# A change to a kernel

A Trainium2 kernel in Tile for eight cores. Each change is traced through the code before it is run; then its result is given, and at the end why.

## The inputs

From the reference program:

~~~python
D_MODEL = 1024
BATCH = 1
SEQ = 512
DEPTH = 1
DEC_BATCH = 1
DEC_SEQ = 512
PAST_LEN = 128
HEAD_DIM = 64
MIX_WIDTH = D_MODEL
A_WIDTH = MIX_WIDTH // 2
B_WIDTH = MIX_WIDTH - A_WIDTH
A_HEADS = A_WIDTH // HEAD_DIM
A_KV_HEADS = A_HEADS // 4
A_GROUP = A_HEADS // A_KV_HEADS
B_HEADS = B_WIDTH // HEAD_DIM
Q_BLOCK = 128
GRID_W = 64
WIN_ROWS = 8
WIN_COLS = 16
ROPE_THETA = 10000.0
ROPE_AXIS_DIM = HEAD_DIM // 2
D_FF = 4 * D_MODEL
EPS = 1e-6
IN_COLS = A_WIDTH + 2 * A_KV_HEADS * HEAD_DIM + 3 * B_WIDTH
kernel_name = "hybrid_gqa_axialrope_natten_encoder"
_drawn_inputs = setup_float32
def setup_float32(seed: int = 0) -> dict:
    key = jax.random.key(0)
    ks = jax.random.split(key, 16)
    f32 = jnp.float32
    def gain(k, shape):
        return (1.0 + 0.02 * jax.random.normal(k, shape)).astype(f32)
    def weight(k, shape, fan_in):
        return (jax.random.normal(k, shape) * fan_in ** -0.5).astype(f32)
    return {
        "x_prompt": jax.random.normal(ks[0], (BATCH, SEQ, D_MODEL), f32),
        "x_sample": jax.random.normal(ks[1], (DEC_BATCH, DEC_SEQ, D_MODEL), f32),
        "norm_attn_g": gain(ks[2], (DEPTH, D_MODEL)),
        "w_in": weight(ks[3], (DEPTH, D_MODEL, IN_COLS), D_MODEL),
        "q_norm_g": gain(ks[4], (DEPTH, HEAD_DIM)),
        "k_norm_g": gain(ks[5], (DEPTH, HEAD_DIM)),
        "nat_rel_bias": (0.1 * jax.random.normal(ks[6], (DEPTH, B_HEADS, 2 * WIN_ROWS - 1, 2 * WIN_COLS - 1))).astype(f32),
        "out_norm_a_g": gain(ks[7], (DEPTH, A_WIDTH)),
        "out_norm_b_g": gain(ks[8], (DEPTH, B_WIDTH)),
        "w_out": weight(ks[9], (DEPTH, MIX_WIDTH, D_MODEL), MIX_WIDTH),
        "norm_mlp_g": gain(ks[10], (DEPTH, D_MODEL)),
        "w_up": weight(ks[11], (DEPTH, D_MODEL, D_FF), D_MODEL),
        "w_down": weight(ks[12], (DEPTH, D_FF, D_MODEL), D_FF),
        "final_norm_g": gain(ks[13], (D_MODEL,)),
    }
def setup_float32(seed=0):
    import zlib
    import numpy as np
    out = dict(_drawn_inputs(seed))
    spreads = {}
    factors = {'q_norm_g': 5.538,
     'k_norm_g': 4.674,
     'out_norm_a_g': 5.317,
     'out_norm_b_g': 5.513,
     'norm_mlp_g': 3.856,
     'final_norm_g': 2.729}
    for name, (base, spread) in spreads.items():
        noise = np.random.default_rng([zlib.crc32(name.encode()), seed]).standard_normal(out[name].shape)
        drawn = base * np.exp(spread * noise) if base else spread * noise
        out[name] = __import__('jax').numpy.asarray(drawn.astype(out[name].dtype))
    for name, factor in factors.items():
        out[name] = (out[name] * factor).astype(out[name].dtype)
    return out
def setup_inputs():
    return {k: jnp.asarray(v).astype(jnp.bfloat16) for k, v in setup_float32(0).items()}
~~~

## The kernel

This version passes the check below.

~~~python
from contextlib import ExitStack
import numpy as np
import concourse.bass as bass
from concourse import mybir
BF = mybir.dt.bfloat16
FH = mybir.dt.float16
F32 = mybir.dt.float32
ACTF = mybir.ActivationFunctionType
OP = mybir.AluOpType
AX = mybir.AxisListType
EPS = 1e-6
BIG = 1e30
GROUPS = [list(range(8))]
def input_shard_spec():
    eight = ("core_a", "core_b", "hbm")
    return {
        "nat_rel_bias": (None, eight, None, None),
        "w_up": (None, None, eight),
        "w_down": (None, eight, None),
    }
def _tables():
    p = np.arange(128)
    pos = np.zeros((128, 4, 2))
    for j in range(4):
        n = j * 128 + p
        pos[:, j, 0] = (n % 64) // 8
        pos[:, j, 1] = (n // 64) * 8 + n % 8
    fr = 10000.0 ** (-np.arange(16, dtype=np.float32) / 16)
    ang = pos[:, :, :, None] * fr
    cos = np.concatenate([np.cos(ang)] * 2, axis=2).reshape(128, 4, 64)
    sin = np.concatenate([-np.sin(ang), np.sin(ang)], axis=2).reshape(128, 4, 64)
    ident = np.eye(128)
    rev = ident[::-1]
    same = (p[:, None] // 4 == p[None, :] // 4) / 1024
    q = 127 - p
    qc = (q // 64) * 8 + q % 8
    delta = np.arange(32)[None, :] - qc[:, None] - 8
    ok = (delta >= -8) & (delta <= 7)
    mask = np.where(ok, 0.0, -1.0)[:, None, :].repeat(8, axis=1).reshape(128, 256)
    a = np.concatenate([ident, cos.reshape(128, 256), sin.reshape(128, 256), mask, rev, same], axis=1)
    return np.ascontiguousarray(a.astype(np.float16))
def kernel(tc, ins, outs):
    nc = tc.nc
    T, V, S, G, SP = nc.tensor, nc.vector, nc.scalar, nc.gpsimd, nc.sync
    consts = nc.inline_tensor(_tables(), name="consts")
    relpad = nc.dram_tensor("relpad", [1, 512], BF)
    relexp = nc.dram_tensor("relexp", [16, 15, 32], BF)
    zeros = nc.inline_tensor(np.zeros((1, 64), np.uint16), name="zeros")[:, :].bitcast(BF)
    with (tc.sbuf_pool(name="sb", bufs=1) as sb, tc.sbuf_pool(name="wk", bufs=2) as wk,
          tc.psum_pool(name="ps", bufs=4) as psp):
        def ps(shape, dt=F32, tag="mm"):
            return psp.tile(shape, dt, tag=tag, name="ps_" + tag)
        def t(shape, dt, name):
            return sb.tile(shape, dt, name=name)
        hT = [t([128, 8, 8, 64], BF, f"hT{s}") for s in range(2)]
        rsT = t([8, 2, 128], F32, "rsT")
        xgT = [t([128, 8, 8, 64], BF, f"xgT{s}") for s in range(2)]
        Y = [t([128, 2, 4, 64], BF, f"Y{s}") for s in range(2)]
        pieces = (((0, 2), (2, 2)), ((0, 1), (1, 1), (2, 1), (3, 1)))
        mo = [[t([128, 8, 256], BF, f"mo{s}{h}") for h in range(2)] for s in range(2)]
        go = [[t([128, 8, 256], BF, f"go{s}{h}") for h in range(2)] for s in range(2)]
        def rows(s, i):
            b, n = pieces[s][i]
            return b // 2, slice(b % 2 * 64, b % 2 * 64 + 64 * n)
        cst = t([128, 256 * 3 + 128 * 3], FH, "cst")
        gin_b = t([128, 8], BF, "gin_b")
        graw = t([128, 2, 64], BF, "graw")
        x = t([128, 1024], BF, "x")
        w = t([128, 8, 3, 2, 64], BF, "w")
        trev = t([128, 8, 32], BF, "trev")
        wo = t([128, 8, 1024], BF, "wo")
        wu = t([128, 8, 512], BF, "wu")
        wd = t([128, 4, 1024], BF, "wd")
        go_b = t([128, 8], BF, "go_b")
        gm_b = t([128, 8], BF, "gm_b")
        gf = t([128, 256], BF, "gf")
        win = ins["w_in"][0].rearrange("(p kb) c -> p kb c", kb=8)
        SP.dma_start(out=cst[:], in_=consts[:, :])
        G.dma_start(out=graw[:, 0], in_=bass.AP(ins["q_norm_g"], 0, [[0, 128], [1, 64]]))
        G.dma_start(out=graw[:, 1], in_=bass.AP(ins["k_norm_g"], 0, [[0, 128], [1, 64]]))
        G.dma_start(out=gin_b[:], in_=ins["norm_attn_g"].rearrange("o (p kb) -> p (o kb)", kb=8))
        pid = nc.partition_id()
        for s, nm in ((0, "x_prompt"), (1, "x_sample")):
            src = ins[nm].rearrange("o (r c) f -> (o r) c f", r=8)[:, bass.ds(pid * 8, 8), :]
            (S if s else SP).dma_start(out=x[s * 64:(s + 1) * 64, :], in_=src)
        S.preload_act_table_set("natural_log_exp_and_others")
        def load_w(cols):
            for m, b, lo, width in cols:
                idx = pid // 4 if width == 128 else pid
                SP.dma_start(out=w[:, :, m, b, :], in_=win[:, :, lo:lo + width][:, :, bass.ds(idx * 64, 64)])
        load_w(((0, 0, 0, 512), (1, 0, 512, 128), (0, 1, 768, 512), (1, 1, 1280, 512)))
        G.dma_start(out=relpad[:, 0:8], in_=zeros[:, 0:8])
        G.dma_start(out=relpad[:, 473:512], in_=zeros[:, 0:39])
        G.dma_start(out=relpad[:, 8:473], in_=ins["nat_rel_bias"].rearrange("o h a b -> (o h) (a b)"))
        def late_loads(after):
            for tile, src in ((wo[:, 0:4, :], ins["w_out"][0, 0:512, :].rearrange("(r dh) o -> r dh o", dh=4)),
                              (wo[:, 4:8, :], ins["w_out"][0, 512:1024, :].rearrange("(r dh) o -> r dh o", dh=4)),
                              (wu[:], ins["w_up"][0].rearrange("(kb p) c -> p kb c", p=128)),
                              (wd[:], ins["w_down"][0].rearrange("(kb p) c -> p kb c", p=128))):
                G.tensor_copy(out=tile[0:1, 0, 0:1], in_=after)
                SP.dma_start(out=tile, in_=src)
            for m, nm in ((0, "out_norm_a_g"), (1, "out_norm_b_g")):
                G.dma_start(out=go_b[:, m * 4:m * 4 + 4], in_=ins[nm].rearrange("o (r dh) -> r (o dh)", dh=4))
            G.dma_start(out=gm_b[:], in_=ins["norm_mlp_g"].rearrange("o (kb p) -> p (o kb)", p=128), allow_slow_non_contiguous=True)
            G.dma_start(out=gf[:], in_=bass.AP(ins["final_norm_g"], 0, [[0, 32], [256, 4], [1, 256]]))
        gqk = t([128, 2, 2, 2, 16], BF, "gqk")
        def const_tile(val, name):
            c = t([128, 1], F32, name)
            V.memset(c[:], val)
            return c
        eps = const_tile(EPS, "eps")
        zero = const_tile(0.0, "zero")
        ones = t([128, 128], BF, "ones")
        V.memset(ones[:], 1.0 / 512)
        warm = t([128, 512], BF, "warm")
        V.memset(warm[:], 0.0)
        identb = t([128, 128], BF, "identb")
        identh = cst[:, 0:128]
        identf = t([128, 128], F32, "identf")
        cosc = cst[:, 128:384].rearrange("p (j d) -> p j d", j=4)
        sinc = cst[:, 384:640].rearrange("p (j d) -> p j d", j=4)
        revb = t([128, 128], BF, "revb")
        same = t([128, 128], F32, "same")
        mask = t([128, 256], F32, "mask")
        tabC = t([128, 4, 2, 64], FH, "tabC")
        tabS = t([128, 4, 2, 64], FH, "tabS")
        kz = [[t([128, 512], FH, f"kz{m}{s}") for s in range(2)] for m in range(2)]
        bias_e = t([128, 2, 2, 8, 8], BF, "bias_e")
        def rstd(out, ss, scale=1.0, r_=None):
            S.activation(out, ss, ACTF.Ln, bias=eps[r_ or slice(0, ss.shape[0])], scale=scale)
            S.activation(out, out, ACTF.Exp, bias=zero[r_ or slice(0, ss.shape[0])], scale=-0.5)
        cc_ctx = tc.collective(replica_groups=GROUPS, sems=27,
                               shared_outs=[a[:] for a in hT + [rsT] + xgT + Y + mo[0] + mo[1] + go[0] + go[1]])
        with cc_ctx as cc:
            sems = iter(cc.sems)
            def send(out, in_, **kw):
                sem = next(sems)
                inc = cc.remote_dma_broadcast_einops(out, in_, remote_sem=sem, **kw)
                cc.wait_inc(sem, inc, acquire=[out])
            junk = t([128, 1024], BF, "junk")
            ss0 = t([128, 1], F32, "ss0")
            rs0 = t([128, 1], F32, "rs0")
            rsmine = t([1, 2, 2, 64], F32, "rsmine")
            hmine = t([128, 8, 2, 64], BF, "hmine")
            wf = t([128, 8, 3, 2, 64], FH, "wf")
            bias_s = t([128, 8, 32], BF, "bias_s")
            ginq = t([128, 8], BF, "ginq")
            E = mybir.EngineType
            order = ExitStack()
            order.enter_context(tc.manual_schedule(engines={E.PE, E.DVE, E.Activation, E.SP, E.Pool}))
            if True:
                V.tensor_copy(out=identb[:], in_=identh)
                V.tensor_copy(out=identf[:], in_=identh)
                def warmup(n):
                    wps = ps([128, 512])
                    for _ in range(n):
                        T.matmul(wps[:], lhsT=warm[:, 0:128], rhs=warm[:], start=True, stop=True)
                def fold(cols):
                    for m, b in cols:
                        src = w[:, :, m, b, :]
                        g_ = ginq if (m, b) == (0, 1) else gin_b
                        if m < 2 and b == 0:
                            for h in range(2):
                                V.tensor_tensor(out=wf[:, :, m, 0, h * 32:h * 32 + 32].rearrange("p k (a f) -> p k a f", a=2),
                                                in0=src.rearrange("p k (a h f) -> p k h a f", a=2, h=2)[:, :, h],
                                                in1=g_[:].unsqueeze(2).unsqueeze(3).to_broadcast([128, 8, 2, 16]), op=OP.mult)
                        else:
                            (G if m == 2 else V).tensor_tensor(out=wf[:, :, m, b, :], in0=src, in1=g_[:].unsqueeze(2).to_broadcast([128, 8, 64]), op=OP.mult)
                V.tensor_scalar(ginq[:], gin_b[:], 0.125, None, OP.mult)
                warmup(8)
                tps = ps([128, 8, 128], BF, "ax")
                for kb in range(8):
                    T.transpose(tps[:, kb, :], x[:, kb::8], identb[:])
                for kh in range(2):
                    o_ = hmine[:, kh * 4:kh * 4 + 4].rearrange("p k s t -> p (k s t)")
                    i_ = tps[:, kh * 4:kh * 4 + 4, :].rearrange("p k t -> p (k t)")
                    if kh:
                        S.copy(o_, i_)
                    else:
                        V.tensor_copy(out=o_, in_=i_)
                S.activation(junk[:], x[:], ACTF.Square, accum_out=ss0[:])
                for kh in range(2):
                    send(hT[0][:, kh * 4:kh * 4 + 4], hmine[:, kh * 4:kh * 4 + 4, 0, :], repeat="R p k t -> S p k R t")
                rstd(rs0[:], ss0[:], 1.0 / 1024)
                fold(((0, 0), (1, 0), (0, 1), (1, 1)))
                warmup(6)
                rps = ps([1, 128], F32, "ax")
                T.matmul(rps[:], lhsT=rs0[:], rhs=identf[:], start=True, stop=True)
                V.tensor_copy(out=rsmine[:], in_=rps[:].rearrange("p (s t) -> p s t", s=2).unsqueeze(2).to_broadcast([1, 2, 2, 64]))
                V.tensor_copy(out=w[0:1, 0, 2, :, 0:1], in_=rsmine[:, :, 0, 0:1])
                load_w(((2, 0, 640, 128), (2, 1, 1792, 512)))
                send(rsT[:], rsmine[:].rearrange("p s d t -> p s (d t)"), repeat="R p s t -> S (R p) s t")
                for kh in range(2):
                    send(hT[1][:, kh * 4:kh * 4 + 4], hmine[:, kh * 4:kh * 4 + 4, 1, :], repeat="R p k t -> S p k R t")
                G.dma_start(out=relexp[:, :, :], in_=bass.AP(relpad, 0, [[1, 16], [31, 15], [1, 32]]))
                for m in range(2):
                    for s in range(2):
                        G.memset(kz[m][s][(1 - m) * 64:(2 - m) * 64, :], 0.0)
                G.memset(bias_e[:], -BIG)
                for m in range(2):
                    V.tensor_scalar(gqk[:, m], graw[:, m].rearrange("p (a h f) -> p h a f", a=2, h=2), 1.0 if m else 0.125, None, OP.mult)
                    gg = gqk[:, m].rearrange("p h a f -> p (h a f)")
                    V.tensor_tensor(out=tabC[:, :, m, :], in0=cosc,
                                    in1=gg.unsqueeze(1).to_broadcast([128, 4, 64]), op=OP.mult)
                    for h in range(2):
                        V.tensor_tensor(out=tabS[:, :, m, h * 32:h * 32 + 32],
                                        in0=sinc[:, :, h * 32:h * 32 + 32],
                                        in1=gg[:, 32 - h * 32:64 - h * 32].unsqueeze(1).to_broadcast([128, 4, 32]), op=OP.mult)
                V.tensor_copy(out=revb[:], in_=cst[:, 896:1024])
                V.tensor_copy(out=same[:], in_=cst[:, 1024:1152])
                V.tensor_scalar(mask[:], cst[:, 640:896], BIG, None, OP.mult)
            for i2 in range(2):
                SP.dma_start(out=trev[i2 * 64:(i2 + 1) * 64], in_=bass.AP(relexp, 8 * 480 * i2, [[32, 8], [480, 8], [1, 256]]))
            late_loads(hT[0][0:1, 4, 0, 0:1])
            yt = [[t([128, 4, 64], BF, f"yt{s}{a}") for a in range(2)] for s in range(2)]
            yT = [[t([64, 512], BF, f"yT{s}{a}") for a in range(2)] for s in range(2)]
            qk = [t([128, 4, 2, 2, 64], FH, f"qk{s}") for s in range(2)]
            vv = [t([128, 4, 2, 66], BF, f"vv{s}") for s in range(2)]
            for s in range(2):
                G.memset(vv[s][:, :, :, 64:66], 1.0)
            qT = [t([128, 512], FH, f"qT{s}") for s in range(2)]
            qTe = [t([128, 2, 64], FH, f"qTe{s}") for s in range(2)]
            rsc = t([128, 2, 4], F32, "rsc")
            def run(g, n=100):
                for _ in range(n):
                    if next(g, 1) == 1:
                        return False
                return True
            pj = {}
            def part(s, j, lo, hi, c0, c1):
                if (s, j) not in pj:
                    pj[s, j] = ps([128, 512])
                for kb in range(lo, hi):
                    T.matmul(pj[s, j][:, c0:c1], lhsT=hT[s][:, kb, 2 * j:2 * j + 2, :].rearrange("p R t -> p (R t)"),
                             rhs=wf[:, kb].rearrange("p a b d -> p (a b d)")[:, c0:c1], start=kb == 0, stop=kb == 7)
            def evac_qk(s, j):
                S.activation(qk[s][:, j].rearrange("p a b d -> p (a b d)"), pj[s, j][:, 0:256], ACTF.Copy, scale=rsc[:, s, j:j + 1])
            def project0():
                for j in range(4):
                    part(0, j, 0, 4, 0, 256)
                rp = ps([128, 2, 8], F32, "ax")
                for s in range(2):
                    T.matmul(rp[:, s, :], lhsT=rsT[:, s, :], rhs=identf[0:8, 0:8], start=True, stop=True)
                for o in range(2):
                    V.tensor_copy(out=rsc[o * 64:o * 64 + 64], in_=rp[o * 64:o * 64 + 64, :, o::2])
                for j in range(4):
                    part(0, j, 4, 8, 0, 256)
                    evac_qk(0, j)
                yield
            def project1():
                for j in range(4):
                    part(1, j, 0, 4, 0, 256)
                    if j == 3:
                        yield
                    part(1, j, 4, 8, 0, 256)
                    yield
                    evac_qk(1, j)
                    yield
            def project_v(s):
                p = ps([128, 4, 2, 64], F32, "mm" if s else "ax")
                for j in range(4):
                    for kb in range(8):
                        T.matmul(p[:, j].rearrange("p a d -> p (a d)"), lhsT=hT[s][:, kb, 2 * j:2 * j + 2, :].rearrange("p R t -> p (R t)"),
                                 rhs=wf[:, kb, 2].rearrange("p b d -> p (b d)"), start=kb == 0, stop=kb == 7)
                    yield
                if s:
                    V.tensor_tensor(out=vv[s][:, :, :, 0:64], in0=p[:], in1=rsc[:, s].unsqueeze(2).unsqueeze(3).to_broadcast([128, 4, 2, 64]), op=OP.mult)
                else:
                    for j in range(4):
                        S.activation(vv[s][:, j, :, 0:64], p[:, j], ACTF.Copy, scale=rsc[:, s, j:j + 1])
                yield
            def rope(s):
                e = G if s else V
                h = []
                for jp in range(2):
                    js = slice(2 * jp, 2 * jp + 2)
                    xa = qk[s][:, js, :, 0, :]
                    sq = wk.tile([128, 2, 2, 64], BF, name="sq")
                    t1 = wk.tile([128, 2, 2, 64], FH, name="t1")
                    t2 = wk.tile([128, 2, 2, 64], FH, name="t2")
                    rr = wk.tile([128, 2, 2], F32, name="rr")
                    h.append((xa, sq, t1, t2, rr))
                    e.tensor_tensor(out=sq[:], in0=xa, in1=xa, op=OP.mult)
                    if not s:
                        V.tensor_reduce(out=rr[:], in_=sq[:], axis=AX.X, op=OP.add)
                        rstd(rr[:], rr[:], 1.0 / 64)
                    e.tensor_tensor(out=t1[:], in0=xa, in1=tabC[:, js], op=OP.mult)
                    for hf in range(2):
                        (G if jp else e).tensor_tensor(out=t2[:, :, :, hf * 32:hf * 32 + 32], in0=xa[:, :, :, 32 - hf * 32:64 - hf * 32],
                                        in1=tabS[:, js, :, hf * 32:hf * 32 + 32], op=OP.mult)
                    if s:
                        yield
                for xa, sq, t1, t2, rr in h:
                    if s:
                        V.tensor_reduce(out=rr[:], in_=sq[:], axis=AX.X, op=OP.add)
                        rstd(rr[:], rr[:], 1.0 / 64)
                    e.tensor_tensor(out=t1[:], in0=t1[:], in1=t2[:], op=OP.add)
                    if s:
                        yield
                    e.tensor_tensor(out=xa, in0=t1[:], in1=rr[:].unsqueeze(3).to_broadcast([128, 2, 2, 64]), op=OP.mult)
                yield
                pq = ps([128, 4, 128], FH, "ax")
                pk = ps([128, 4, 128], FH, "ax")
                for jj in ((0, 1), (2, 3)):
                    c_ = slice(jj[0] * 128, jj[0] * 128 + 256)
                    for j in jj:
                        T.transpose(pk[:, j, :], qk[s][:, j, 1].rearrange("p b d -> p (b d)"), identh)
                    for j in jj:
                        T.transpose(pq[:, j, :], qk[s][:, j, 0].rearrange("p b d -> p (b d)"), identh)
                    if s == 0:
                        S.copy(kz[0][s][0:64, c_], pk[0:64].rearrange("p j t -> p (j t)")[:, c_])
                        V.tensor_copy(out=qT[s][:, c_], in_=pq[:].rearrange("p j t -> p (j t)")[:, c_])
                        yield
                if s:
                    S.copy(kz[0][s][0:64, :], pk[0:64].rearrange("p j t -> p (j t)"))
                    yield
                    V.tensor_copy(out=qT[s][:], in_=pq[:].rearrange("p j t -> p (j t)"))
                    yield
                S.copy(kz[1][s][64:128, :], pk[64:128].rearrange("p j t -> p (j t)"))
                V.tensor_copy(out=qTe[s][:], in_=pq[:].rearrange("p j (b t) -> p (j b) t", b=2)[:, ::7, :])
                yield
            def bias_tables():
                G.tensor_tensor(out=bias_s[:].rearrange("p a b -> p (a b)"), in0=trev[:].rearrange("p a b -> p (a b)"),
                                in1=mask[:], op=OP.add)
                for lo in range(2):
                    half = 1 - lo
                    for blk in range(2):
                        G.tensor_copy(out=bias_e[half * 64:half * 64 + 64, lo, blk], in_=trev[half * 64:half * 64 + 64, :, 8 + blk * 8:16 + blk * 8])
            class Unit:
                def __init__(u, s, a, i):
                    u.s, u.a, u.i = s, a, i
                def scores(u):
                    s, i = u.s, u.i
                    p = u.p = ps([128, 2, 256])
                    if u.a:
                        T.matmul(p[:].rearrange("p a k -> p (a k)"), lhsT=qT[s][:, i * 128:(i + 1) * 128], rhs=kz[0][s][:], start=True, stop=True)
                        return
                    for jj in range(2):
                        j = i * 2 + jj
                        if j < 3:
                            brhs = bias_s[:].rearrange("p r (b c) -> p b r c", c=8)
                            q_ = qT[s][:, 64 + 128 * j:192 + 128 * j]
                            k_ = kz[1][s][:, 128 * j:128 * j + 256]
                        else:
                            brhs = bias_e[:].rearrange("p l b r c -> p (l b r c)")
                            q_ = qTe[s][:].rearrange("p a b -> p (a b)")
                            k_ = kz[1][s][:].rearrange("p (a b) -> p a b", b=128)[:, ::3, :]
                        T.matmul(p[:, jj, :], lhsT=revb[:], rhs=brhs, start=True, stop=False)
                        T.matmul(p[:, jj, :], lhsT=q_, rhs=k_, start=False, stop=True)
                def softmax(u):
                    p = u.p
                    u.P = wk.tile([128, 512], FH, name="P", tag="P", bufs=4)
                    nm = wk.tile([128, 2], F32, name="nm", tag="nm", bufs=4)
                    if u.a:
                        V.tensor_reduce(out=nm[:, 0:1], in_=p[:].rearrange("p a k -> p (a k)"), axis=AX.X, op=OP.max, negate=True)
                        S.activation(u.P[:], p[:].rearrange("p a k -> p (a k)"), ACTF.Exp, bias=nm[:, 0:1])
                        return
                    V.tensor_reduce(out=nm[:], in_=p[:], axis=AX.X, op=OP.max, negate=True)
                    for jj in range(2):
                        S.activation(u.P[:, jj * 256:jj * 256 + 256], p[:, jj, :], ACTF.Exp, bias=nm[:, jj:jj + 1])
                def transpose(u, act):
                    pt = ps([128, 4, 128], FH, "ax")
                    for k in range(4):
                        T.transpose(pt[:, k, :], u.P[:, k * 128:(k + 1) * 128], identh)
                    u.PT = wk.tile([128, 4, 128], FH, name="PT", tag="PT", bufs=3)
                    if act:
                        S.copy(u.PT[:], pt[:])
                    else:
                        V.tensor_copy(out=u.PT[:], in_=pt[:])
                def values(u):
                    s, i, PT = u.s, u.i, u.PT
                    y = ps([128, 2, 66], F32, "ax")
                    rc = wk.tile([128, 2], F32, name="rc", tag="rc", bufs=4)
                    if u.a:
                        for kt in range(4):
                            T.matmul(y[:, 0, 0:65], lhsT=PT[:, kt, :], rhs=vv[s][:, kt, 0, 0:65], start=kt == 0, stop=kt == 3)
                        V.reciprocal(rc[:, 0:1], y[:, 0, 64:65])
                        V.tensor_scalar(yt[s][0][:, i, :], y[:, 0, 0:64], rc[:, 0:1], None, OP.mult)
                        return
                    for jj in range(2):
                        j = i * 2 + jj
                        kts = (j, j + 1) if j < 3 else (0, 3)
                        for k in range(2):
                            T.matmul(y[:, jj, 0:65], lhsT=PT[:, jj * 2 + k, :], rhs=vv[s][:, kts[k], 1, 0:65], start=k == 0, stop=k == 1)
                    V.reciprocal(rc[:], y[:, :, 64])
                    V.tensor_tensor(out=yt[s][1][:, 2 * i:2 * i + 2, :], in0=y[:, :, 0:64],
                                    in1=rc[:].unsqueeze(2).to_broadcast([128, 2, 64]), op=OP.mult)
            def ship(s, m):
                yp = ps([64, 512], BF, "ax")
                for i in range(4):
                    if m == 0:
                        o_ = yp[:, i * 128:(i + 1) * 128]
                    elif i < 3:
                        o_ = yp[:, 64 + 128 * i:192 + 128 * i]
                    else:
                        o_ = yp[:].rearrange("p (a b) -> p a b", b=64)[:, ::7, :]
                    T.transpose(o_, yt[s][m][:, i, :], identb[:])
                S.copy(yT[s][m][:], yp[:])
                send(Y[s][:, m], yT[s][m][:].rearrange("p (S t) -> p S t", S=8),
                     rearrange="R (dl dh) S t -> S (R dl) dh t", sizes=dict(dh=4))
            def units(s):
                return [Unit(s, True, i) for i in range(4)] + [Unit(s, False, i) for i in range(2)]
            x1mine = [t([128, 8, 64], BF, f"x1mine{s}") for s in range(2)]
            x1r = [t([128, 2, 256], BF, f"x1r{s}") for s in range(2)]
            r2 = [t([128, 2], F32, f"r2{s}") for s in range(2)]
            acc = [t([128, 2], F32, f"acc{s}") for s in range(2)]
            def wout(s):
                sq = wk.tile([128, 2, 4, 64], BF, name="sqy", bufs=1)
                Yn = wk.tile([128, 2, 4, 64], BF, name="Yn")
                for m in range(2):
                    V.tensor_tensor(out=sq[:, m], in0=Y[s][:, m], in1=Y[s][:, m], op=OP.mult)
                    G.tensor_tensor(out=Yn[:, m], in0=Y[s][:, m], in1=go_b[:, m * 4:m * 4 + 4].unsqueeze(2).to_broadcast([128, 4, 64]), op=OP.mult)
                    yield
                p = ps([128, 2, 64], F32, "ax")
                for m in range(2):
                    for dh in range(4):
                        T.matmul(p[:, m, :], lhsT=ones[:], rhs=sq[:, m, dh, :], start=dh == 0, stop=dh == 3)
                rb = wk.tile([128, 2, 64], F32, name="rb")
                rstd(rb[:], p[:])
                yield
                for m in range(2):
                    V.tensor_tensor(out=Yn[:, m], in0=Yn[:, m], in1=rb[:, m].unsqueeze(1).to_broadcast([128, 4, 64]), op=OP.mult)
                yield
                xg = wk.tile([128, 8, 64], BF, name="xg")
                for oh in range(2):
                    p = ps([128, 4, 64])
                    for o4 in range(4):
                        ob = oh * 4 + o4
                        T.matmul(p[:, o4, :], lhsT=x[:, ob * 128:(ob + 1) * 128], rhs=identb[:, s * 64:s * 64 + 64], start=True, stop=False)
                        for k in range(8):
                            T.matmul(p[:, o4, :], lhsT=wo[:, k, ob * 128:(ob + 1) * 128], rhs=Yn[:, k // 4, k % 4, :], start=False, stop=k == 7)
                    sl = slice(oh * 4, oh * 4 + 4)
                    V.tensor_tensor(out=xg[:, sl], in0=p[:], in1=gm_b[:, sl].unsqueeze(2).to_broadcast([128, 4, 64]), op=OP.mult)
                    S.copy(x1mine[s][:, sl], p[:])
                    send(xgT[s][:, sl], xg[:, sl, :], repeat="R p k t -> S p k R t")
                    yield
            def row_sums(a, r_=slice(0, 128)):
                p = ps([128, a.shape[1]], F32, "ax")
                T.matmul(p[r_], lhsT=same[r_, r_], rhs=a[r_], start=True, stop=True)
                return p
            def residual(s):
                p = ps([64, 8, 128], BF, "ax")
                for kb in range(8):
                    T.transpose(p[:, kb, :], x1mine[s][:, kb, :], identb[:])
                x1n = wk.tile([64, 1024], BF, name="x1n", bufs=1)
                S.copy(x1n[:], p[:].rearrange("p k f -> p (k f)"))
                for h in range(2):
                    SP.dma_start(out=x1r[s][:, h, :], in_=x1n[h * 32:h * 32 + 32, :])
                yield
                for h in range(2):
                    S.activation(junk[:, 0:256], x1r[s][:, h], ACTF.Square, accum_out=acc[s][:, h:h + 1])
                yield
                p = row_sums(acc[s])
                V.tensor_scalar(r2[s][:], p[:], EPS, None, OP.add)
                V.reciprocal(r2[s][:], r2[s][:])
                yield
            uT = [t([128, 4, 4, 8, 16], BF, f"uT{s}") for s in range(2)]
            def up(s):
                for f in range(4):
                    p = ps([128, 512])
                    for kb in range(8):
                        T.matmul(p[:], lhsT=wu[:, kb, f * 128:(f + 1) * 128], rhs=xgT[s][:, kb].rearrange("p R t -> p (R t)"), start=kb == 0, stop=kb == 7)
                        if s == 0 and f == 0 and kb == 3:
                            yield
                    r = wk.tile([128, 512], F32, name="relu", tag="relu", bufs=2)
                    pv, rv = (a_[:].rearrange("p (R b t) -> p b R t", R=8, b=4) for a_ in (p, r))
                    for b_ in (slice(0, 2), slice(2, 4)) if f == 3 else (slice(0, 4),):
                        S.activation(rv[:, b_], pv[:, b_], ACTF.Relu)
                        if s == 0 and f < 3:
                            yield
                        V.tensor_tensor(out=uT[s][:, f, b_], in0=rv[:, b_], in1=rv[:, b_], op=OP.mult)
                    yield
            def down(s):
                for b in range(4):
                    dn = wk.tile([128, 4, 256], BF, name="dn", bufs=3)
                    for q in range(2):
                        p = ps([128, 512])
                        for f in range(4):
                            T.matmul(p[:], lhsT=uT[s][:, f, b].rearrange("p R t -> p (R t)"),
                                     rhs=wd[:, f, q * 512:(q + 1) * 512], start=f == 0, stop=f == 3)
                        o_ = dn[:, q * 2:q * 2 + 2, :].rearrange("p a n -> p (a n)")
                        if q or (s == 1 and b >= 2):
                            S.copy(o_, p[:])
                        else:
                            V.tensor_copy(out=o_, in_=p[:])
                        if (s, b, q) in ((0, 1, 0), (1, 3, 0)):
                            yield
                    lo = b % 2 * 64
                    send(mo[s][b // 2][lo:lo + 64, :, :], dn[:], rearrange="R (S t) q n -> S (t q) R n", sizes=dict(t=16))
                    yield
            def finish(s, i):
                b, n = pieces[s][i]
                h, r_ = rows(s, i)
                m_ = mo[s][h][r_]
                x2 = wk.tile([128, 256], F32, name="x2")
                if s and i < 2:
                    dsum = wk.tile([128, 256], F32, name="dsum")
                    V.tensor_reduce(out=dsum[r_], in_=m_.rearrange("p R n -> p n R"), axis=AX.X, op=OP.add)
                elif s == 0:
                    h4 = wk.tile([128, 4, 256], F32, name="h4", bufs=1)
                    dsum = wk.tile([128, 256], F32, name="dsum")
                    G.tensor_tensor(out=h4[:], in0=m_[:, 0:4], in1=m_[:, 4:8], op=OP.add)
                    G.tensor_tensor(out=h4[:, 0:2], in0=h4[:, 0:2], in1=h4[:, 2:4], op=OP.add)
                    G.tensor_tensor(out=dsum[:], in0=h4[:, 0], in1=h4[:, 1], op=OP.add)
                else:
                    dsum = ps([128, 256], F32, "ax")
                    for R in range(8):
                        T.matmul(dsum[r_], lhsT=identb[r_, r_], rhs=m_[:, R, :], start=R == 0, stop=R == 7)
                if s == 0:
                    yield
                V.scalar_tensor_tensor(x2[r_], dsum[r_], r2[s][r_, h:h + 1], x1r[s][r_, h], OP.mult, OP.add)
                ac = wk.tile([128, 1], F32, name="acc2")
                if s:
                    V.tensor_tensor_reduce(junk[r_, 0:256], x2[r_], x2[r_], 1.0, 0.0, OP.mult, OP.add, accum_out=ac[r_])
                else:
                    S.activation(junk[r_, 0:256], x2[r_], ACTF.Square, accum_out=ac[r_])
                yield
                pr = row_sums(ac, r_)
                r3 = wk.tile([128, 1], F32, name="r3")
                rstd(r3[r_], pr[r_], r_=r_)
                fo = t([128, 256], BF, f"fo{s}{b}")
                V.scalar_tensor_tensor(fo[r_], x2[r_], r3[r_], gf[r_], OP.mult, OP.mult)
                send(go[s][h][r_], fo[r_], repeat="R p n -> S p R n")
                yield
                dst = outs[s][0].rearrange("(r R c) (q n) -> r (c q) R n", r=8, R=8, q=4)
                for r in range(2 * n):
                    (S if (s, i) == (1, 3) and r % 2 else SP).dma_start(out=dst[b * 2 + r], in_=go[s][h][r_.start + r * 32:r_.start + r * 32 + 32])
                yield
            p0, p1, r0, r1 = project0(), project1(), rope(0), rope(1)
            w0, w1 = wout(0), wout(1)
            u0, u1 = up(0), up(1)
            d0, d1 = down(0), down(1)
            n0, n1 = residual(0), residual(1)
            f = {(s, i): finish(s, i) for s in range(2) for i in range(len(pieces[s]))}
            def seq(*gs):
                for g in gs:
                    run(g, 1)
            def go_(*gs):
                return [lambda g=g: run(g, 1) for g in gs]
            v0, v1 = project_v(0), project_v(1)
            run(p0)
            run(r0, 1)
            seq(p1, p1, p1, p1, p1, p1)
            run(r0, 1)
            run(p1, 1)
            run(r0)
            fold(((2, 0), (2, 1)))
            a, b = units(0), units(1)
            fill = {0: (p1, p1, r1, r1), 1: (v0, v0), 2: (v0, v0, v0), 3: (r1,), 4: (r1,), 5: (r1,), 8: (r1,)}
            for k in range(-1, 9):
                if k < 5:
                    a[k + 1].scores()
                if k in (5, 6):
                    run(v1, 1)
                if 0 <= k - 2 < 6:
                    a[k - 2].transpose(k in (3, 4, 7))
                if 0 <= k < 6:
                    a[k].softmax()
                if k == 0:
                    bias_tables()
                if k == 7:
                    ship(0, 0)
                seq(*fill.get(k, ()))
                if k >= 3:
                    a[k - 3].values()
            ship(0, 1)
            run(r1, 1)
            b[0].scores()
            b[0].softmax()
            run(r1, 1)
            b[1].scores()
            run(v1, 2)
            run(w0, 3)
            b[1].softmax()
            b[0].transpose(True)
            b[2].scores()
            warmup(1)
            run(w0, 1)
            run(v1)
            b[2].softmax()
            run(w0)
            b[1].transpose(False)
            b[0].values()
            b[3].scores()
            b[2].transpose(True)
            b[3].softmax()
            b[1].values()
            b[4].scores()
            b[4].softmax()
            run(u0, 1)
            b[3].transpose(True)
            b[2].values()
            b[5].scores()
            b[5].softmax()
            run(n0, 1)
            run(u0, 1)
            b[4].transpose(False)
            b[3].values()
            run(u0, 2)
            b[5].transpose(False)
            b[4].values()
            ship(1, 0)
            run(u0, 2)
            b[5].values()
            run(u0, 2)
            ship(1, 1)
            seq(w1, d0, n0, w1, d0, w1, d0, w1, w1, w1, f[0, 0], d0, n0, n1, d0, f[0, 0])
            seq(u1, f[0, 1], f[0, 0], u1, u1, f[0, 1], u1, n1, f[0, 0])
            seq(d1, f[0, 1], n1, d1, f[0, 1], f[1, 0], d1, d1, f[1, 1], f[1, 0], d1, f[1, 2], f[1, 1])
            warmup(3)
            seq(f[1, 3], f[1, 2], f[1, 3], f[1, 0], f[1, 1], f[1, 2], f[1, 3])
            order.close()
~~~

## The check

Each version is built for the chip and then run in the instruction-level simulator with its race detector on. The run must end, and the outputs must be finite and agree with the reference within bounds. A version can fail by a data race, a semaphore race, a deadlock, NaN or inf, wrong values, a read of memory that it has not written, or a refusal by the build. The simulator fills memory that was never written with NaN and refuses most reads of bytes that still belong to an earlier tile. Tile gives a tile its slot at its first write; tiles of one tag take their slots in the order in which the code first writes them, while other ready work may be reordered; a deadlock over slots is found when the kernel is built. The race detector takes semaphore waits and drains, with what follows from them, as order. Queue order serves between TensorE's matmuls and transposes, except in the row-tile case below; on another engine it does not order a compute instruction's write after an earlier compute instruction's read, whatever the distance. It also counts as data races, when nothing orders them, two engines on one PSUM bank and 32-partition quadrant, reads included; two matmuls from different row tiles of one tiling mode into one bank and quadrant; and two Pool instructions in which different Q7 cores both read or both write the same 16 partitions, the cores being counted from each operand's start partition. A wait on an engine's compute instruction covers its earlier compute instructions. Most reads of SBUF or PSUM bytes last written under another tensor's name are refused, padding included.

## Change 1, to the kernel above

~~~diff
--- before.py
+++ after.py
@@ -606,7 +606,7 @@
             ship(1, 1)
             seq(w1, d0, n0, w1, d0, w1, d0, w1, w1, w1, f[0, 0], d0, n0, n1, d0, f[0, 0])
             seq(u1, f[0, 1], f[0, 0], u1, u1, f[0, 1], u1, n1, f[0, 0])
-            seq(d1, f[0, 1], n1, d1, f[0, 1], f[1, 0], d1, d1, f[1, 1], f[1, 0], d1, f[1, 2], f[1, 1])
+            seq(d1, f[0, 1], n1, d1, f[0, 1], f[1, 0], d1, d1, f[1, 1], d1, f[1, 0], f[1, 2])
             warmup(3)
-            seq(f[1, 3], f[1, 2], f[1, 3], f[1, 0], f[1, 1], f[1, 2], f[1, 3])
+            seq(f[1, 3], f[1, 1], f[1, 2], f[1, 3], f[1, 0], f[1, 1], f[1, 2], f[1, 3])
             order.close()
~~~

### Trace

1. The diff, in order.
 - Hunk line 1, the `seq(d1, ...)` call: the fifth `d1` moves ahead of the second `f[1, 0]`, and the trailing second `f[1, 1]` is removed. This touches PSUM tags "mm" and "ax", the `wk` tags dn, x2, dsum, acc2 and r3, and the order of `next(sems)`.
 - Hunk line 2, after `warmup(3)`: `f[1, 1]` is inserted between the first `f[1, 3]` and the second `f[1, 2]`.
 - No shape, index or operand changes.

2. Trips of `finish(1, i)`. The yield under `if s == 0` is skipped, which leaves three trips:
 - A: dsum, x2, acc2.
 - B: `row_sums`, r3, fo, `send`.
 - C: output DMAs.

 Trips of `down(1)`: b0, b1, b2, then b3 with q=0 (the yield at `(1, 3, 0)`), then b3 with q=1 and its send. That is five.
 - Old order: f10A, d1#3, d1#4, f11A, f10B, d1#5, f12A, f11B, warmup, f13A, f12B, f13B, then four Cs.
 - New order: f10A, d1#3, d1#4, f11A, d1#5, f10B, f12A, warmup, f13A, f11B, f12B, f13B, then four Cs.

 Each `f[1, i]` still gets exactly three trips and `d1` still gets five, so no send or output DMA is dropped.

3. Does any A now run before its data is sent? f12A reads `mo[1][1][0:64]`, sent by d1#3. f13A reads `mo[1][1][64:128]`, sent by d1#5. f10A and f11A read `mo[1][0]`, sent by d1#1 and d1#2. `r2[1]` is written by the third `n1`, before f10A. All of these still precede; closed by the order in step 2.

4. Semaphores. `send` does `sem = next(sems)`, so d1#5 now takes the iterator value that f10B took, and the reverse. Each send keeps its own semaphore, every core traces the same program, and the number of sends is the same. Closed by `sem = next(sems)`.

5. PSUM. "ax" has 4 slots. f12A and f13A each write `dsum = ps([128, 256], F32, "ax")`, read by the x2 instruction of the same trip. `row_sums` takes one per B, read by `rstd` within B. No PSUM tile is carried from A to B, so four slots suffice. In "mm", d1's tiles are evacuated in their own trip and `warmup(3)` has no reader. Nothing fails here by itself.

6. `wk` slots: the pool has `bufs=2`, and `x2 = wk.tile([128, 256], F32, name="x2")` gives no `bufs`. x2 is written in A and read last in B, by `V.scalar_tensor_tensor(fo[r_], x2[r_], r3[r_], gf[r_], ...)`. How many x2 are alive at once?
 - Before f10A, `f[0, 1]` has had its B (its third trip is the `f[0, 1]` just after the first `n1, d1`), and `f[0, 0]` is finished.
 - f10A: x2 takes slot 0, say.
 - f11A: x2 takes slot 1.
 - f10B: its fo reads slot 0, which is then free.
 - f12A: x2 takes slot 0.
 - f13A: x2 needs slot 1, still owned by f11's x2. The last reader of that tile is f11B's fo, now traced after f13A. Slot 0 belongs to f12, whose B is later still.

 In the old order f11B came before f13A, so slot 1 was free.

7. Could the scheduler run f11B ahead and free the slot? All of this lies under `tc.manual_schedule(engines={E.PE, E.DVE, E.Activation, E.SP, E.Pool})`, closed only by `order.close()` at the end, so the written order is kept on DVE. f13A's x2 write is a `V` instruction, and f11B's fo is a later `V` instruction on the same queue. The write waits for the release, the release needs fo, and fo stands behind the write. The manual order keeps the engine's later instructions behind it, so nothing on the engine passes the blocked write. The cycle closes.

8. A second instance: `ac = wk.tile([128, 1], F32, name="acc2")` is also two deep, written in A and read by `row_sums(ac, r_)` in B. f13A's `accum_out=ac[r_]` would need f11's slot, whose reader is the TensorE matmul in f11B. It has the same shape but stands one V instruction later. dsum from `wk` is used only for `i < 2` and is read within A; r3 lives only within B. Neither adds a cycle.

9. Weighing. Data order, semaphores and PSUM hold. Three finishes of stream 1 (f11, f12, f13) now have x2 open over two slots, with the releasing trip behind the third write on the same ordered engine. This holds on every schedule and is met at build time, before any value exists. The forecast is a deadlock over the x2 slot at f13's first trip.

Verdict before the run: it deadlocks (chance of passing: 3 in 100).

### Result

The version deadlocked.

~~~text
concourse.bass_interp.DeadlockException: Deadlock detected!
Tile x2_1393 (needed by I-1403, InstTensorScalarPtr from kernel.py::511) is waiting for a slot of tag 'x2' (without tag= or offset=, a tile's tag is its name) of pool 'wk' (bufs=2); all of that tag's slots are held by x2_1353, x2_1376.
If the tiles on a line above must be live at the same time, raise bufs= for their tag or give some of them another tag.
Core 0, ins I-1405, InstCustomDveAnt from kernel.py::514 deadlocked waiting for instruction I-1403, InstTensorScalarPtr from kernel.py::511 to complete in instruction I-1405
Core 0, ins I-1412, InstTensorScalarPtr from kernel.py::522 deadlocked waiting for instruction I-1405, InstCustomDveAnt from kernel.py::514 to start in instruction I-1412
Core 0, ins I-1413, InstRemoteDMABroadcastHostgenTriggerAnt from kernel.py::138 deadlocked waiting for instruction I-1412, InstTensorScalarPtr from kernel.py::522 to complete in instruction I-1413
Core 0, ins I-1414, InstRemoteWaitInc from kernel.py::139 deadlocked waiting for instruction I-1413, InstRemoteDMABroadcastHostgenTriggerAnt from kernel.py::138 to complete in instruction I-1414
Core 0, ins I-1421, InstTensorScalarPtr from kernel.py::522 deadlocked waiting for instruction I-1412, InstTensorScalarPtr from kernel.py::522 to start in instruction I-1421
Core 0, ins I-1422, InstRemoteDMABroadcastHostgenTriggerAnt from kernel.py::138 deadlocked waiting for instruction I-1421, InstTensorScalarPtr from kernel.py::522 to complete in instruction I-1422
Core 0, ins I-1422, InstRemoteDMABroadcastHostgenTriggerAnt from kernel.py::138 deadlocked waiting for instruction I-1414, InstRemoteWaitInc from kernel.py::139 to start in instruction I-1422
Core 0, ins I-1423, InstRemoteWaitInc from kernel.py::139 deadlocked waiting for instruction I-1422, InstRemoteDMABroadcastHostgenTriggerAnt from kernel.py::138 to complete in instruction I-1423
[cut]
~~~

## Trying a fix

Step 6 found it: x2_1393, needed by I-1403, is f13's; holders x2_1353 and x2_1376 are f11's and f12's, and I-1412 is f11's fo. Three are live, so x2 needs bufs=3. acc2 also has three live tiles (step 8) and gets the same depth.

~~~diff
--- before.py
+++ after.py
@@ -493,5 +493,5 @@
                 h, r_ = rows(s, i)
                 m_ = mo[s][h][r_]
-                x2 = wk.tile([128, 256], F32, name="x2")
+                x2 = wk.tile([128, 256], F32, name="x2", bufs=3)
                 if s and i < 2:
                     dsum = wk.tile([128, 256], F32, name="dsum")
@@ -510,5 +510,5 @@
                     yield
                 V.scalar_tensor_tensor(x2[r_], dsum[r_], r2[s][r_, h:h + 1], x1r[s][r_, h], OP.mult, OP.add)
-                ac = wk.tile([128, 1], F32, name="acc2")
+                ac = wk.tile([128, 1], F32, name="acc2", bufs=3)
                 if s:
                     V.tensor_tensor_reduce(junk[r_, 0:256], x2[r_], x2[r_], 1.0, 0.0, OP.mult, OP.add, accum_out=ac[r_])
~~~

At most f11, f12 and f13 are open between their first and second trips, so three slots let f13's x2 and acc2 be written before f11's fo and row sum. The extra space is 1024 bytes plus one small slot, against a total of about 199 KiB of roughly 208 KiB. PSUM tiles still do not cross trips, and every send keeps its buffer and semaphore. A hidden second fault looks unlikely. Chance of passing: 93 in 100.

The patched version passed the check.

The run confirms that three x2 slots let this trip order build and pass; it was not run on a chip. The patch cures the fault for the check: it keeps every moved trip, adds no order, and gives up 1024 bytes per partition for x2 and a small slot for acc2. The x2 hunk was not run without the acc2 hunk, so the need for the latter is not proven. Moving f[1, 1]'s second trip back before f[1, 3]'s first would also free a slot, but takes back part of the change.

## Why change 1 failed

A tile keeps its slot until its last reader, and manual order is not rearranged until `order.close()`; this comes from the message and the code. A reader that stands behind the blocked write on the same engine cannot free the slot. The kernel before the change has the same two-slot x2, but there f[1, 1]'s second trip came before f[1, 3]'s first, so at most two were live.

On a chip. The build stops while the instructions are being ordered, so no program exists and nothing reaches a chip.

The trace in hindsight. The trace's forecast was right. Steps 6 and 7 decided it, and the message confirms both the tag and the queue wait.

Step 6 misplaces a trip: "its third trip is the `f[0, 1]` just after the first `n1, d1`". The third is the one directly after that call's first `d1`, before `n1`; the one after `n1, d1` is the fourth. The conclusion stands.

Step 8 says of acc2, "It has the same shape". It does not: f[1, 1]'s acc2 is last read by a TensorE matmul, which is not queued behind the vector write and needs nothing from it. By the code no acc2 cycle forms (not run with x2 alone deepened). The patched version keeps this trip order, but it deepens acc2 as well, so it does not test this.

To carry over. When generator trips are reordered under a manual schedule, count the tiles of each tag open between first write and last read against its bufs. Where there are more, check whether the releasing reader is queued behind the blocked write on the same engine, or depends on it through another engine.
